# A change to a kernel

A Trainium2 kernel in Tile. Each change is traced through the code before it is run; then its result is given, and at the end why.

## The inputs

From the reference program:

~~~python
D_MODEL = 1024
BATCH = 1
SEQ = 2048
DEPTH = 1
CHUNK = 64
N_META = 16
D_CONV = D_MODEL // 2
N_SB_HEADS = 8
SB_HEAD_DIM = 64
D_SB = N_SB_HEADS * SB_HEAD_DIM
D_MIX = D_CONV + D_SB
CONV_WIDTH = 31
Q_BLOCK = 128
D_IN_PROJ = 3 * D_CONV + 4 * D_SB
RMS_EPS = 1e-6
LN_EPS = 1e-5
kernel_name = "hymba_conformer_stickbreaking_trunk"
_drawn_inputs = setup_inputs
def setup_inputs(seed: int = 0) -> dict:
    key = jax.random.key(seed)
    ks = jax.random.split(key, 12)
    f32 = jnp.float32
    nrm = lambda k, shape, s: jax.random.normal(k, shape, f32) * s
    return {
        "x": nrm(ks[0], (BATCH, SEQ, D_MODEL), 1.0),
        "meta_tokens": nrm(ks[1], (N_META, D_MODEL), 1.0),
        "pre_norm_g": 1.0 + nrm(ks[2], (DEPTH, D_MODEL), 0.02),
        "post_norm_g": 1.0 + nrm(ks[3], (DEPTH, D_MODEL), 0.02),
        "w_in": nrm(ks[4], (DEPTH, D_MODEL, D_IN_PROJ), D_MODEL ** -0.5),
        "conv_w": nrm(ks[5], (DEPTH, CONV_WIDTH, D_CONV), CONV_WIDTH ** -0.5),
        "conv_b": nrm(ks[6], (DEPTH, D_CONV), 0.02),
        "conv_ln_g": 1.0 + nrm(ks[7], (DEPTH, D_CONV), 0.02),
        "conv_ln_b": nrm(ks[8], (DEPTH, D_CONV), 0.02),
        "w_pw2": nrm(ks[9], (DEPTH, D_CONV, D_CONV), D_CONV ** -0.5),
        "b_pw2": nrm(ks[10], (DEPTH, D_CONV), 0.02),
        "w_out": nrm(ks[11], (DEPTH, D_MIX, D_MODEL), D_MIX ** -0.5),
    }
def setup_inputs(seed=0):
    import zlib
    import numpy as np
    out = dict(_drawn_inputs(seed))
    spreads = {}
    factors = {'post_norm_g': 4.248,
     'conv_b': 3.023,
     'conv_ln_g': 4.783,
     'conv_ln_b': 5.923,
     'b_pw2': 3.341}
    for name, (base, spread) in spreads.items():
        noise = np.random.default_rng([zlib.crc32(name.encode()), seed]).standard_normal(out[name].shape)
        drawn = base * np.exp(spread * noise) if base else spread * noise
        out[name] = __import__('jax').numpy.asarray(drawn.astype(out[name].dtype))
    for name, factor in factors.items():
        out[name] = (out[name] * factor).astype(out[name].dtype)
    return out
~~~

## The kernel

This version passes the check below. Lines that stand in the diff are not repeated here, as marked.

~~~python
# ... lines 1 to 4 stand in the diff
from concourse import mybir
from concourse._compat import with_exitstack
from concourse.masks import make_identity
F32 = mybir.dt.float32
F32R = mybir.dt.float32r
BF16 = mybir.dt.bfloat16
AF = mybir.ActivationFunctionType
ALU = mybir.AluOpType
PSUM = bass.MemoryType.PSUM
DRAM = bass.MemoryType.DRAM
P = 128
D = 1024
KD = D // P
SEQ = 2048
NM = 16
TC = 512
NCH = SEQ // TC
NTB = TC // P
CC = 512
NJ = CC // P
NH = 8
HD = 64
CW = 31
HIST = CW - 1
# ... lines 29 to 34 stand in the diff
    nc = tc.nc
    const = ctx.enter_context(tc.tile_pool(name="const", bufs=1))
    sb = ctx.enter_context(tc.tile_pool(name="sb", bufs=1))
    ps = ctx.enter_context(tc.tile_pool(name="ps", bufs=1, space=PSUM))
    dr = ctx.enter_context(tc.tile_pool(name="dr", bufs=1, space=DRAM))
    def T(tag, shape, bufs, dt=F32):
        return sb.tile(shape, dt, tag=tag, name=tag, bufs=bufs)
    def PT(tag, shape, bufs=2):
        return ps.tile(shape, F32, tag=tag, name=tag, bufs=bufs)
    ident = const.tile([P, P], F32, name="ident")
    make_identity(nc, ident)
    cp = const.tile([P, NJ * CW + KD + 4 * NJ], F32, name="cp")
    nc.sync.dma_start(cp, cpack)
    cw = cp[:, 0 : NJ * CW].rearrange("p (j w) -> p j w", w=CW)
    o = NJ * CW
    preg = cp[:, o : o + KD]
    o += KD
    convb = cp[:, o : o + NJ]
# ... lines 53 to 80 stand in the diff
    sscr = dr.tile([NCH, NJ, P, TC], F32, name="sscr")
# ... lines 82 to 184 stand in the diff
                nc.scalar.activation(sgb[:, o : o + n], pt, AF.Sigmoid)
            def ev_a(pt, o, n):
# ... lines 187 to 218 stand in the diff
                    nc.tensor.transpose(
# ... lines 220 to 257 stand in the diff
            acc = T("acc", [P, TC], 4)
            nc.vector.tensor_scalar(
                acc, ct[j][:, 0:TC], cw[:, j, 0:1], convb[:, j : j + 1], op0=ALU.mult, op1=ALU.add
            )
            for w in range(1, CW):
                nc.vector.scalar_tensor_tensor(
                    acc, ct[j][:, w : w + TC], cw[:, j, w : w + 1], acc, op0=ALU.mult, op1=ALU.add
                )
            accs.append(acc)
        return accs
    def conv_tail(c, accs, mixc):
# ... lines 269 to 291 stand in the diff
            for tb in range(NTB):
                nc.tensor.transpose(
# ... lines 294 to 333 stand in the diff
                    nc.sync.dma_start(
# ... lines 335 to 493 stand in the diff
    def merge(main, mw, fill, fw):
        dm = df = 0.0
        am = af = True
        while am or af:
            if am and (not af or dm * fw <= df * mw):
                try:
                    dm += next(main)
                except StopIteration:
                    am = False
            else:
                try:
                    df += next(fill)
# ... lines 506 to 542 stand in the diff
    f = {n: np.asarray(a) for n, a in inputs.items()}
    cols = lambda a: a.reshape(-1, P).T
    cw = f["conv_w"][0].T.reshape(NJ, P, CW).transpose(1, 0, 2).reshape(P, NJ * CW)
    arrays = {
        "x": np.ascontiguousarray(f["x"][0]),
        "meta": np.ascontiguousarray(f["meta_tokens"]),
        "cpack": np.ascontiguousarray(
            np.concatenate(
                [cw, cols(f["pre_norm_g"])]
                + [cols(f[n]) for n in ("conv_b", "conv_ln_g", "conv_ln_b", "b_pw2")],
                axis=1,
            )
        ),
        "post_g": np.ascontiguousarray(f["post_norm_g"]),
        "w_in": np.ascontiguousarray(f["w_in"][0]),
        "w_pw2": np.ascontiguousarray(f["w_pw2"][0]),
        "w_out": np.ascontiguousarray(f["w_out"][0]),
    }
    nc = _bacc.Bacc("TRN2", target_bir_lowering=False, num_devices=1)
    aps = {
        n: nc.dram_tensor(n, a.shape, F32, kind="ExternalInput").ap() for n, a in arrays.items()
    }
    out = nc.dram_tensor("out", (SEQ, D), F32, kind="ExternalOutput").ap()
    with tile.TileContext(nc) as tc:
        trunk(tc, out=out, **aps)
    res = _run(nc, [arrays], core_ids=[0])
    return res.results[0]["out"].reshape(1, SEQ, D)
~~~

## The check

Each version is built for the chip and then run in the instruction-level simulator with its race detector on. The run must end, and the outputs must be finite and agree with the reference within bounds. A version can fail by a data race, a semaphore race, a deadlock, NaN or inf, wrong values, a read of memory that it has not written, or a refusal by the build. The simulator fills memory that was never written with NaN and refuses most reads of bytes that still belong to an earlier tile. Tile gives a tile its slot at its first write; tiles of one tag take their slots in the order in which the code first writes them, while other ready work may be reordered; a deadlock over slots is found when the kernel is built.

## Change 1, to the kernel above

~~~diff
--- before.py
+++ after.py
@@ -1,4 +1,4 @@
-from contextlib import ExitStack, nullcontext
+from contextlib import ExitStack
 import numpy as np
 import concourse.bass as bass
 import concourse.tile as tile
@@ -29,6 +29,7 @@
 NPROJ = 3584
 MS = NM + 1
 SCALE = HD ** -0.5
+EV, WR, WH, BE, PR = 7, 2, 4, 8, 5
 G_A, G_B, G_CG, G_Q, G_K, G_V, G_SG = (4 * i for i in range(7))
 @with_exitstack
 def trunk(ctx: ExitStack, tc: tile.TileContext, x, meta, cpack, post_g, w_in, w_pw2, w_out, out):
@@ -53,28 +54,30 @@
     lng = cp[:, o + NJ : o + 2 * NJ]
     lnb = cp[:, o + 2 * NJ : o + 3 * NJ]
     bpw = cp[:, o + 3 * NJ : o + 4 * NJ]
-    postg = const.tile([P, D], F32, name="postg")
-    nc.sync.dma_start(postg, post_g.to_broadcast([P, D]))
     nhalf = const.tile([P, 1], F32, name="nhalf")
     nc.gpsimd.memset(nhalf, -0.5)
-    tri = const.tile([P, TC], F32, name="tri")
+    tri = const.tile([P, P], F32, name="tri")
     nc.gpsimd.memset(tri, 0.0)
     zero = nc.gpsimd.to_reg(0.0)
     one = nc.gpsimd.to_reg(1.0)
     nc.gpsimd.affine_select(
-        tri[:, TC - P : TC], tri[:, TC - P : TC], pattern=[[-1, P]],
-        compare_op=ALU.is_gt, fill=one, base=0, channel_multiplier=1,
+        tri, tri, pattern=[[-1, P]], compare_op=ALU.is_gt, fill=one, base=0, channel_multiplier=1
     )
+    zcol = const.tile([P, 1], F32, name="zcol")
+    nc.gpsimd.memset(zcol, 0.0)
     vm = const.tile([P, 2, NJ, P], F32R, name="vm")
-    nc.gpsimd.memset(vm.bitcast(F32), 0.0)
-    kmeta = const.tile([P, NH, NM], F32R, name="kmeta")
+    km = const.tile([P, 2, NJ, 2 * NM], F32R, name="km")
+    zt = const.tile([P, TC], F32, name="zt")
     cm = const.tile([P, NTB, NH, MS], F32, name="cm")
-    nc.gpsimd.memset(cm, 0.0)
     sgm = const.tile([P, NTB, NH, MS], F32, name="sgm")
-    nc.gpsimd.memset(sgm, 0.0)
     ct = [const.tile([P, HIST + TC], F32, name=f"ct{j}") for j in range(NJ)]
-    for j in range(NJ):
-        nc.gpsimd.memset(ct[j][:, 0 : HIST - NM], 0.0)
+    def clear():
+        for j in range(NJ):
+            nc.gpsimd.memset(ct[j][:, 0 : HIST - NM], 0.0)
+        nc.gpsimd.memset(km.bitcast(F32), 0.0)
+        nc.gpsimd.memset(vm.bitcast(F32), 0.0)
+        nc.gpsimd.memset(cm, 0.0)
+        nc.gpsimd.memset(sgm, 0.0)
     kscr = dr.tile([NH, 2, HD, NM + SEQ], F32, name="kscr")
     qscr = dr.tile([NH, 2, HD, NM + SEQ], F32, name="qscr")
     vscr = dr.tile([NJ, NM + SEQ, 2 * P], F32, name="vscr")
@@ -82,103 +85,160 @@
     gscr = dr.tile([NCH, NJ, P, TC], F32, name="gscr")
     uh = sb.tile([P, KD, NM + TC], F32R, name="uh")
     ul = sb.tile([P, KD, NM + TC], F32R, name="ul")
-    after = {}
-    def behind(what):
-        return tc.issue_after(after[what].ins) if what in after else nullcontext()
     def rstd_of(acc, n, eps, rows=P):
         v = T("st1", [P, 1], 8)
         nc.gpsimd.tensor_scalar(v[:rows], acc[:rows], 1.0 / n, eps, op0=ALU.mult, op1=ALU.add)
         r = T("st2", [P, 1], 8)
         nc.gpsimd.tensor_tensor(r[:rows], v[:rows], nhalf[:rows], op=ALU.pow)
         return r
-    def slab(w, n0, nk):
-        hs, ls = [], []
-        for k0 in range(0, nk, 4):
-            raw = T("wr", [P, 4, P], 2)
-            nc.sync.dma_start(
-                raw, w[k0 * P : (k0 + 4) * P, n0 : n0 + P].rearrange("(k p) n -> p k n", p=P)
-            )
-            hi = T("wh", [P, 4, P], 3, F32R)
-            nc.scalar.activation(hi, raw, AF.Copy)
-            lo = T("wl", [P, 4, P], 3, F32R)
-            nc.gpsimd.tensor_tensor(lo, raw, hi.bitcast(F32), op=ALU.subtract)
-            hs.append(hi)
-            ls.append(lo)
-        return hs, ls
+    def ev():
+        return T("ev", [P, NM + TC], EV)
+    def sumsq(t, rows=P):
+        junk = T("ev", [P, D], EV, BF16)
+        acc = T("st0", [P, 1], 8)
+        nc.scalar.activation(junk[:rows], t, AF.Square, accum_out=acc[:rows])
+        return acc
+    def split(y, hi, lo):
+        nc.scalar.activation(hi, y, AF.Copy)
+        nc.gpsimd.tensor_tensor(lo, y, hi.bitcast(F32), op=ALU.subtract)
+    def specs():
+        def proj_specs():
+            for j in range(NJ):
+                yield w_in, (G_B + j) * P, KD
+                yield w_in, (G_A + j) * P, KD
+            for g in (G_K, G_V, G_Q, G_SG):
+                for j in range(NJ):
+                    yield w_in, (g + j) * P, KD
+        def out_specs():
+            for n in range(KD):
+                yield w_out, n * P, KD
+        yield from proj_specs()
+        for c in range(NCH):
+            if c > 0:
+                yield from out_specs()
+            for j in range(NJ):
+                yield w_in, (G_CG + j) * P, KD
+                yield w_pw2, j * P, NJ
+            if c + 1 < NCH:
+                yield from proj_specs()
+        yield from out_specs()
+    def slabs():
+        for w, n0, nk in specs():
+            parts = []
+            for k0 in range(0, nk, 4):
+                raw = T("wr", [P, 4, P], WR)
+                nc.sync.dma_start(
+                    raw,
+                    w[k0 * P : (k0 + 4) * P, n0 : n0 + P].rearrange("(k p) n -> p k n", p=P),
+                )
+                hi = T("wh", [P, 4, P], WH, F32R)
+                lo = T("wl", [P, 4, P], WH, F32R)
+                split(raw, hi, lo)
+                parts.append((hi, lo))
+            yield (w, n0), parts
+    slab_iter = slabs()
+    ready = [next(slab_iter)]
+    def weights(w, n0):
+        key, parts = ready.pop()
+        assert key[0] is w and key[1] == n0
+        nxt = next(slab_iter, None)
+        if nxt is not None:
+            ready.append(nxt)
+        return parts
     def mm3(pt, w, mh, ml, nk):
-        hs, ls = w
         for k in range(nk):
-            h, l = hs[k // 4][:, k % 4, :], ls[k // 4][:, k % 4, :]
+            h, l = (t[:, k % 4, :] for t in w[k // 4])
             nc.tensor.matmul(pt, h, mh(k), start=(k == 0), stop=False)
             nc.tensor.matmul(pt, h, ml(k), start=False, stop=False)
-            last = nc.tensor.matmul(pt, l, mh(k), start=False, stop=(k == nk - 1))
-        return last
+            nc.tensor.matmul(pt, l, mh(k), start=False, stop=(k == nk - 1))
+            if k % 2 and k < nk - 1:
+                yield 1.32
     def segs(c, with_meta):
         if c == 0 and with_meta:
             h = (NM + TC) // 2
             return [(0, h), (h, h)]
         return [(NM, TC)]
+    def meta_in():
+        m = T("tok", [P, NTB, D], 1)[:NM, 0]
+        nc.sync.dma_start(m, meta)
+        r = rstd_of(sumsq(m, NM), D, 1e-6, NM)
+        nc.vector.tensor_scalar(m, m, r[:NM], None, op0=ALU.mult)
+        pt = PT("T", [P, KD, NM])
+        for k in range(KD):
+            nc.tensor.transpose(pt[:, k, :], m[:, k * P : (k + 1) * P], ident[:NM, :NM])
+        for k in range(KD):
+            g = preg[:, k : k + 1]
+            nc.scalar.activation(uh[:, k, 0:NM], pt[:, k, :], AF.Copy, scale=g)
+            nc.vector.scalar_tensor_tensor(
+                ul[:, k, 0:NM], pt[:, k, :], g, uh[:, k, 0:NM].bitcast(F32),
+                op0=ALU.mult, op1=ALU.subtract,
+            )
     def norm_in(c):
         if c == 0:
-            m = T("tok", [P, D], 5)
-            nc.sync.dma_start(m[:NM], meta)
-            junk = T("junk", [P, D], 1, BF16)
-            acc = T("st0", [P, 1], 8)
-            nc.scalar.activation(junk[:NM], m[:NM], AF.Square, accum_out=acc[:NM])
-            r = rstd_of(acc, D, 1e-6, NM)
-            nc.vector.tensor_scalar(m[:NM], m[:NM], r[:NM], None, op0=ALU.mult)
-            pt = PT("T", [P, KD, NM])
-            for k in range(KD):
-                nc.tensor.transpose(pt[:, k, :], m[:NM, k * P : (k + 1) * P], ident[:NM, :NM])
-            for k in range(KD):
-                g = preg[:, k : k + 1]
-                nc.scalar.activation(uh[:, k, 0:NM], pt[:, k, :], AF.Copy, scale=g)
-                nc.vector.scalar_tensor_tensor(
-                    ul[:, k, 0:NM], pt[:, k, :], g, uh[:, k, 0:NM].bitcast(F32),
-                    op0=ALU.mult, op1=ALU.subtract,
-                )
-        xs = []
+            meta_in()
+        xs = T("tok", [P, NTB, D], 1)
         for tb in range(NTB):
-            t = T("tok", [P, D], 5)
+            t = xs[:, tb]
             nc.sync.dma_start(t, x[c * TC + tb * P : c * TC + (tb + 1) * P, :])
-            junk = T("junk", [P, D], 1, BF16)
-            acc = T("st0", [P, 1], 8)
-            nc.scalar.activation(junk, t, AF.Square, accum_out=acc)
-            r = rstd_of(acc, D, 1e-6)
+            r = rstd_of(sumsq(t), D, 1e-6)
             nc.vector.tensor_scalar(t, t, r, None, op0=ALU.mult)
-            xs.append(t)
-        yield 2
+        return xs
+    def turn_in(c, load):
+        xs = load[c]
         for k in range(KD):
             pt = PT("T", [P, TC])
-            with behind("proj"):
-                for tb in range(NTB):
-                    nc.tensor.transpose(
-                        pt[:, tb * P : (tb + 1) * P], xs[tb][:, k * P : (k + 1) * P], ident
-                    )
+            for tb in range(NTB):
+                nc.tensor.transpose(
+                    pt[:, tb * P : (tb + 1) * P], xs[:, tb, k * P : (k + 1) * P], ident
+                )
             g = preg[:, k : k + 1]
             nc.scalar.activation(uh[:, k, NM:], pt, AF.Copy, scale=g)
             nc.vector.scalar_tensor_tensor(
                 ul[:, k, NM:], pt, g, uh[:, k, NM:].bitcast(F32), op0=ALU.mult, op1=ALU.subtract
             )
-            yield 0.5
+            yield 0.43
     def proj(c, g, evac, with_meta):
-        w = slab(w_in, g * P, KD)
+        w = weights(w_in, g * P)
         for o, n in segs(c, with_meta):
             pt = PT("mm", [P, TC])
-            last = mm3(
+            yield from mm3(
                 pt[:, :n], w,
                 lambda k: uh[:, k, o : o + n], lambda k: ul[:, k, o : o + n], KD,
             )
             evac(pt[:, :n], o, n)
-        after["proj"] = last
-    def silu_to(pt, dst, n):
-        sg = T("ev", [P, TC], 4)
-        nc.scalar.activation(sg[:, :n], pt, AF.Sigmoid)
-        nc.vector.tensor_tensor(dst, pt, sg[:, :n], op=ALU.mult)
+            yield 1.32
+    def qk_proj(c, g, scr, with_meta):
+        for j in range(NJ):
+            o0 = 0 if (with_meta and c == 0) else NM
+            hi = T("ehl", [P, NM + TC], 3, F32R)
+            lo = T("ehl", [P, NM + TC], 3, F32R)
+            def ev_qk(pt, o, n):
+                nc.scalar.activation(hi[:, o : o + n], pt, AF.Copy)
+                nc.vector.tensor_tensor(
+                    lo[:, o : o + n], pt, hi[:, o : o + n].bitcast(F32), op=ALU.subtract
+                )
+            yield from proj(c, g + j, ev_qk, with_meta)
+            for i, t in ((0, hi), (1, lo)):
+                nc.sync.dma_start(
+                    scr[2 * j : 2 * j + 2, i, :, c * TC + o0 : (c + 1) * TC + NM],
+                    t[:, o0:].bitcast(F32),
+                )
+            if g == G_Q:
+                later.append(lambda hi=hi, lo=lo, j=j: meta_scores(j, hi, lo))
+                if j:
+                    later.pop(0)()
+                    yield 0.66
+    def meta_scores(j, hi, lo):
+        pt = PT("mm", [P, TC])
+        zp = pt[: 2 * NM]
+        nc.tensor.matmul(zp, km[:, 0, j, :], hi[:, NM:], start=True, stop=False)
+        nc.tensor.matmul(zp, km[:, 0, j, :], lo[:, NM:], start=False, stop=False)
+        nc.tensor.matmul(zp, km[:, 1, j, :], hi[:, NM:], start=False, stop=True)
+        nc.scalar.activation(zt[2 * j * NM : 2 * (j + 1) * NM], zp, AF.Copy)
     def in_proj(c):
         base = HIST - NM
         for j in range(NJ):
-            sgb = T("e528", [P, NM + TC], 2)
+            sgb = ev()
             if c > 0:
                 nc.vector.tensor_copy(ct[j][:, 0:HIST], ct[j][:, TC : TC + HIST])
             def ev_b(pt, o, n):
@@ -187,32 +247,14 @@
                 nc.vector.tensor_tensor(
                     ct[j][:, base + o : base + o + n], pt, sgb[:, o : o + n], op=ALU.mult
                 )
-            proj(c, G_B + j, ev_b, True)
-            yield 5.3
-            proj(c, G_A + j, ev_a, True)
-            yield 5.3
-        for g, scr, wm in ((G_Q, qscr, False), (G_K, kscr, True)):
-            for j in range(NJ):
-                o0 = 0 if (wm and c == 0) else NM
-                hi = T("ehl", [P, NM + TC], 3, F32R)
-                lo = T("ehl", [P, NM + TC], 3, F32R)
-                def ev_qk(pt, o, n):
-                    nc.scalar.activation(hi[:, o : o + n], pt, AF.Copy)
-                    nc.vector.tensor_tensor(
-                        lo[:, o : o + n], pt, hi[:, o : o + n].bitcast(F32), op=ALU.subtract
-                    )
-                proj(c, g + j, ev_qk, wm)
-                for i, t in ((0, hi), (1, lo)):
-                    nc.sync.dma_start(
-                        scr[2 * j : 2 * j + 2, i, :, c * TC + o0 : (c + 1) * TC + NM],
-                        t[:, o0:].bitcast(F32),
-                    )
-                yield 5.3
-        for j in range(NJ):
-            vt = T("e528", [P, NM + TC], 2)
+            yield from proj(c, G_B + j, ev_b, True)
+            yield from proj(c, G_A + j, ev_a, True)
+        yield from qk_proj(c, G_K, kscr, True)
+        for j in range(NJ):
+            vt = ev()
             def ev_v(pt, o, n):
                 nc.scalar.activation(vt[:, o : o + n], pt, AF.Copy)
-            proj(c, G_V + j, ev_v, True)
+            yield from proj(c, G_V + j, ev_v, True)
             def split_v(src, rows, t0, nb):
                 pt = PT("T", [P, NTB, 2, HD])
                 for b in range(nb):
@@ -220,38 +262,51 @@
                         pt[:rows, b].rearrange("p h d -> p (h d)"),
                         src[:, b * rows : (b + 1) * rows], ident,
                     )
-                vv = T("vv", [P, NTB, 4, HD], 1, F32R)
-                hi, lo = vv[:rows, 0:nb, 0::3, :], vv[:rows, 0:nb, 1:3, :]
-                nc.scalar.activation(hi, pt[:rows, 0:nb], AF.Copy)
-                nc.vector.tensor_tensor(lo, pt[:rows, 0:nb], hi.bitcast(F32), op=ALU.subtract)
-                nc.sync.dma_start(
-                    vscr[j, t0 : t0 + nb * rows, :].rearrange("(b p) d -> p b d", p=rows),
-                    vv[:rows, 0:nb].rearrange("p b k d -> p b (k d)").bitcast(F32),
-                )
+                for b in range(0, nb, 2):
+                    n = min(2, nb - b)
+                    vv = T("ehl", [P, 2, 4, HD], 3, F32R)
+                    hi, lo = vv[:rows, 0:n, 0::3, :], vv[:rows, 0:n, 1:3, :]
+                    src = pt[:rows, b : b + n]
+                    nc.scalar.activation(hi, src, AF.Copy)
+                    nc.vector.tensor_tensor(lo, src, hi.bitcast(F32), op=ALU.subtract)
+                    t1 = t0 + b * rows
+                    nc.sync.dma_start(
+                        vscr[j, t1 : t1 + n * rows, :].rearrange("(b p) d -> p b d", p=rows),
+                        vv[:rows, 0:n].rearrange("p b k d -> p b (k d)").bitcast(F32),
+                    )
             if c == 0:
                 split_v(vt[:, 0:NM], NM, 0, 1)
-            split_v(vt[:, NM:], P, NM + c * TC, NTB)
-            yield 5.8
+            later.append(lambda vt=vt, f=split_v: f(vt[:, NM:], P, NM + c * TC, NTB))
+            if j:
+                later.pop(0)()
+                yield 0.43
         if c == 0:
-            nc.sync.dma_start(
-                kmeta.bitcast(F32), kscr[:, :, :, 0:NM].rearrange("h l d s -> (l d) h s")
-            )
+            while later:
+                later.pop(0)()
             for h in range(NH):
-                e = h % 2
+                e, j = h % 2, h // 2
+                rows = slice(e * HD, (e + 1) * HD)
                 for i in range(2):
+                    nc.sync.dma_start(
+                        km[rows, i, j, e * NM : (e + 1) * NM].bitcast(F32), kscr[h, i, :, 0:NM]
+                    )
                     blk = (0 if i == 0 else 1) if e == 0 else (3 if i == 0 else 2)
                     nc.sync.dma_start(
-                        vm[h * NM : (h + 1) * NM, i, h // 2, e * HD : (e + 1) * HD].bitcast(F32),
-                        vscr[h // 2, 0:NM, blk * HD : (blk + 1) * HD],
+                        vm[h * NM : (h + 1) * NM, i, j, rows].bitcast(F32),
+                        vscr[j, 0:NM, blk * HD : (blk + 1) * HD],
                     )
+        yield from qk_proj(c, G_Q, qscr, False)
         for j in range(NJ):
             def ev_g(pt, o, n):
-                sg = T("ev", [P, TC], 4)
+                sg = ev()[:, :TC]
                 nc.scalar.activation(sg, pt, AF.Sigmoid)
                 nc.vector.tensor_tensor(sg, pt, sg, op=ALU.mult)
                 nc.sync.dma_start(gscr[c, j], sg)
-            proj(c, G_SG + j, ev_g, False)
-            yield 5.3
+            yield from proj(c, G_SG + j, ev_g, False)
+            if later:
+                later.pop(0)()
+                yield 0.43
+    later = []
     def conv(c):
         accs = []
         for j in range(NJ):
@@ -269,23 +324,20 @@
         xh = []
         for tb in range(NTB):
             pt = PT("T", [P, CC])
-            with behind("out"):
-                for j in range(NJ):
-                    nc.tensor.transpose(
-                        pt[:, j * P : (j + 1) * P], accs[j][:, tb * P : (tb + 1) * P], ident
-                    )
+            for j in range(NJ):
+                nc.tensor.transpose(
+                    pt[:, j * P : (j + 1) * P], accs[j][:, tb * P : (tb + 1) * P], ident
+                )
             st = T("bst", [P, 6], 4)
             nc.vector.bn_stats(st, pt)
             mv = T("bmv", [P, 2], 4)
             nc.vector.bn_aggr(mv, st)
-            v = T("st1", [P, 1], 8)
-            nc.gpsimd.tensor_scalar(v, mv[:, 1:2], 1.0, 1e-5, op0=ALU.mult, op1=ALU.add)
-            r = T("st2", [P, 1], 8)
-            nc.gpsimd.tensor_tensor(r, v, nhalf, op=ALU.pow)
+            r = rstd_of(mv[:, 1:2], 1, 1e-5)
             xt = T("mixc", [P, CC], 8)
-            nc.vector.tensor_scalar(xt, pt, mv[:, 0:1], r, op0=ALU.subtract, op1=ALU.mult)
+            nc.vector.tensor_scalar(xt, pt, mv[:, 0:1], None, op0=ALU.subtract)
+            nc.vector.tensor_scalar(xt, xt, r, None, op0=ALU.mult)
             xh.append(xt)
-            yield 0.5
+            yield 0.43
         sw = []
         for j in range(NJ):
             pt = PT("T", [P, TC])
@@ -294,40 +346,37 @@
                     pt[:, tb * P : (tb + 1) * P], xh[tb][:, j * P : (j + 1) * P], ident
                 )
             g, b = lng[:, j : j + 1], lnb[:, j : j + 1]
-            y = T("ev", [P, TC], 4)
+            sg = ev()[:, :TC]
+            nc.scalar.activation(sg, pt, AF.Sigmoid, scale=g, bias=b)
+            y = ev()[:, :TC]
             nc.vector.tensor_scalar(y, pt, g, b, op0=ALU.mult, op1=ALU.add)
-            sg = T("ev", [P, TC], 4)
-            nc.scalar.activation(sg, pt, AF.Sigmoid, scale=g, bias=b)
             nc.gpsimd.tensor_tensor(y, y, sg, op=ALU.mult)
             hi = T("mixs", [P, TC], 8, F32R)
-            nc.scalar.activation(hi, y, AF.Copy)
             lo = T("mixs", [P, TC], 8, F32R)
-            nc.gpsimd.tensor_tensor(lo, y, hi.bitcast(F32), op=ALU.subtract)
+            split(y, hi, lo)
             sw.append((hi, lo))
-            yield 0.5
-        for j in range(NJ):
-            gate = T("ev", [P, TC], 4)
+            yield 0.43
+        for j in range(NJ):
+            gate = ev()[:, :TC]
             def ev_g(pt, o, n):
-                silu_to(pt, gate, n)
-            proj(c, G_CG + j, ev_g, False)
-            yield 5.3
-            w = slab(w_pw2, j * P, NJ)
+                nc.scalar.activation(gate, pt, AF.Sigmoid)
+                nc.vector.tensor_tensor(gate, pt, gate, op=ALU.mult)
+            yield from proj(c, G_CG + j, ev_g, False)
+            w = weights(w_pw2, j * P)
             pt = PT("mm", [P, TC])
-            mm3(pt, w, lambda k: sw[k][0], lambda k: sw[k][1], NJ)
-            y = T("ev", [P, TC], 4)
+            yield from mm3(pt, w, lambda k: sw[k][0], lambda k: sw[k][1], NJ)
+            y = ev()[:, :TC]
             nc.vector.scalar_tensor_tensor(
                 y, pt, bpw[:, j : j + 1], gate, op0=ALU.add, op1=ALU.mult
             )
             hi = T("mixc", [P, TC], 8, F32R)
-            nc.scalar.activation(hi, y, AF.Copy)
             lo = T("mixc", [P, TC], 8, F32R)
-            nc.gpsimd.tensor_tensor(lo, y, hi.bitcast(F32), op=ALU.subtract)
+            split(y, hi, lo)
             mixc.append((hi, lo))
-            yield 2.7
+            yield 1.32
     def attention(c, mixs):
-        zm = T("zm", [P, NTB, NH, NM], 1)
-        for h in range(NH):
-            e = h % 2
+        heads = {}
+        def load_q(h):
             q2 = T("q2", [P, 2, TC], 2, F32R)
             for i in range(2):
                 for half in range(2):
@@ -335,159 +384,216 @@
                         q2[half * HD : (half + 1) * HD, i, :].bitcast(F32),
                         qscr[h, i, :, NM + c * TC : NM + (c + 1) * TC],
                     )
-            av = PT("av", [P, TC])
-            prev = [None] * NTB
-            for kc in range(c, -1, -1):
-                diag = kc == c
-                s0 = NM + kc * TC
-                kk = T("kk", [P, TC], 2, F32R)
-                nc.sync.dma_start(
-                    kk.bitcast(F32), kscr[h, :, :, s0 : s0 + TC].rearrange("l d s -> (l d) s")
-                )
-                vv = T("vk", [P, NTB, P], 2, F32R)
-                nc.sync.dma_start(
-                    vv.bitcast(F32),
-                    vscr[h // 2, s0 : s0 + TC, e * P : (e + 1) * P].rearrange(
-                        "(b p) d -> p b d", p=P
-                    ),
-                )
-                aa = []
-                for r in range(NTB):
-                    wd = P * (r + 1) if diag else TC
-                    wz = max(wd, 256)
-                    z = PT("z", [P, TC])
-                    for i in range(2):
-                        nc.tensor.matmul(
-                            z[:, :wz], q2[:, i, r * P : (r + 1) * P], kk[:, :wz],
-                            start=(i == 0), stop=(i == 1),
-                        )
-                    a = T("beta", [P, TC], 6)
-                    nc.scalar.activation(a[:, :wd], z[:, :wd], AF.Sigmoid, scale=SCALE)
-                    nc.scalar.activation(z[:, :wd], z[:, :wd], AF.Sigmoid, scale=-SCALE)
-                    pr = T("pr", [P, TC + 1], 5)
-                    if diag:
-                        nc.vector.tensor_tensor_scan(
-                            pr[:, 0:wd][:, ::-1], z[:, :wd][:, ::-1],
-                            tri[:, TC - wd :][:, ::-1], 1.0, op0=ALU.mult, op1=ALU.max,
-                        )
-                        nc.gpsimd.affine_select(
-                            a[:, wd - P : wd], a[:, wd - P : wd], pattern=[[-1, P]],
-                            compare_op=ALU.is_gt, fill=zero, base=0, channel_multiplier=1,
-                        )
-                        nc.gpsimd.tensor_tensor(
-                            a[:, : wd - 1], a[:, : wd - 1], pr[:, 1:wd], op=ALU.mult
-                        )
-                    else:
-                        nc.gpsimd.tensor_copy(pr[:, TC : TC + 1], prev[r][:, 0:1])
-                        nc.vector.tensor_tensor_scan(
-                            pr[:, 0:TC][:, ::-1], z[:, ::-1],
-                            tri[:, 0:1].to_broadcast([P, TC]), prev[r][:, 0:1],
-                            op0=ALU.mult, op1=ALU.max,
-                        )
-                        nc.gpsimd.tensor_tensor(a, a, pr[:, 1 : TC + 1], op=ALU.mult)
-                    prev[r] = pr
-                    aa.append(a)
-                for b in range(NTB):
-                    r0 = b if diag else 0
-                    pt = PT("T", [P, TC])
-                    for r in range(r0, NTB):
-                        nc.tensor.transpose(
-                            pt[:, r * P : (r + 1) * P], aa[r][:, b * P : (b + 1) * P], ident
-                        )
-                    ah = T("ah", [P, TC], 2, F32R)
-                    nc.scalar.activation(ah[:, r0 * P :], pt[:, r0 * P :], AF.Copy)
-                    al = T("al", [P, TC], 2, F32R)
-                    nc.vector.tensor_tensor(
-                        al[:, r0 * P :], pt[:, r0 * P :], ah[:, r0 * P :].bitcast(F32),
-                        op=ALU.subtract,
+            heads[h] = dict(q2=q2, prev=[None] * NTB)
+        def load_k(h, kc):
+            s0 = NM + kc * TC
+            kk = T("kk", [P, TC], 2, F32R)
+            nc.sync.dma_start(
+                kk.bitcast(F32), kscr[h, :, :, s0 : s0 + TC].rearrange("l d s -> (l d) s")
+            )
+            return kk
+        def load_v(h, kc):
+            s0, e = NM + kc * TC, h % 2
+            vk = T("vk", [P, NTB, P], 2, F32R)
+            nc.sync.dma_start(
+                vk.bitcast(F32),
+                vscr[h // 2, s0 : s0 + TC, e * P : (e + 1) * P].rearrange(
+                    "(b p) d -> p b d", p=P
+                ),
+            )
+            return vk
+        def weigh(u, r):
+            h, kc, diag, kk = u["h"], u["kc"], u["diag"], u["kk"]
+            hd = heads[h]
+            prev = hd["prev"]
+            wd = P * (r + 1) if diag else TC
+            wz = max(wd, 256)
+            z = PT("z", [P, TC])
+            for i in range(2):
+                nc.tensor.matmul(
+                    z[:, :wz], hd["q2"][:, i, r * P : (r + 1) * P], kk[:, :wz],
+                    start=(i == 0), stop=(i == 1),
+                )
+            a = T("beta", [P, TC], BE)
+            nc.scalar.activation(a[:, :wd], z[:, :wd], AF.Sigmoid, scale=SCALE)
+            nc.scalar.activation(z[:, :wd], z[:, :wd], AF.Sigmoid, scale=-SCALE)
+            pr = T("pr", [P, TC + 1], PR)
+            if diag:
+                d0 = wd - P
+                nc.vector.tensor_tensor_scan(
+                    pr[:, d0:wd][:, ::-1], z[:, d0:wd][:, ::-1], tri[:, ::-1], 1.0,
+                    op0=ALU.mult, op1=ALU.max,
+                )
+                if d0:
+                    nc.vector.tensor_tensor_scan(
+                        pr[:, 0:d0][:, ::-1], z[:, 0:d0][:, ::-1],
+                        zcol.to_broadcast([P, d0]), pr[:, d0 : d0 + 1],
+                        op0=ALU.mult, op1=ALU.max,
                     )
-                    last = kc == 0 and b == NTB - 1
-                    first = diag and b == 0
-                    nc.tensor.matmul(
-                        av[:, r0 * P :], vv[:, b, :], ah[:, r0 * P :], start=first, stop=False
-                    )
-                    nc.tensor.matmul(
-                        av[:, r0 * P :], vv[:, b, :], al[:, r0 * P :], start=False, stop=last
-                    )
-                yield 3.5 if diag else 5.2
-            zp = PT("z", [P, NTB, NM])
-            for r in range(NTB):
-                for i in range(2):
-                    nc.tensor.matmul(
-                        zp[:, r, :], q2[:, i, r * P : (r + 1) * P], kmeta[:, h, :],
-                        start=(i == 0), stop=(i == 1),
-                    )
-                nc.gpsimd.tensor_copy(cm[:, r, h, NM : NM + 1], prev[r][:, 0:1])
-            nc.vector.tensor_copy(zm[:, :, h, :], zp)
-            m, l = e * HD, (1 - e) * HD
-            tmp = T("ev", [P, TC], 4)
+                nc.gpsimd.affine_select(
+                    a[:, wd - P : wd], a[:, wd - P : wd], pattern=[[-1, P]],
+                    compare_op=ALU.is_gt, fill=zero, base=0, channel_multiplier=1,
+                )
+                nc.gpsimd.tensor_tensor(
+                    a[:, : wd - 1], a[:, : wd - 1], pr[:, 1:wd], op=ALU.mult
+                )
+            else:
+                nc.gpsimd.tensor_copy(pr[:, TC : TC + 1], prev[r][:, 0:1])
+                nc.vector.tensor_tensor_scan(
+                    pr[:, 0:TC][:, ::-1], z[:, ::-1],
+                    zcol.to_broadcast([P, TC]), prev[r][:, 0:1],
+                    op0=ALU.mult, op1=ALU.max,
+                )
+                nc.gpsimd.tensor_tensor(a, a, pr[:, 1 : TC + 1], op=ALU.mult)
+            prev[r] = pr
+            u["a"].append(a)
+            if kc == 0:
+                nc.gpsimd.tensor_copy(cm[:, r, h, NM : NM + 1], pr[:, 0:1])
+        def flip(u, b):
+            r0 = b if u["diag"] else 0
+            pt = PT("T", [P, TC])
+            for r in range(r0, NTB):
+                nc.tensor.transpose(
+                    pt[:, r * P : (r + 1) * P], u["a"][r][:, b * P : (b + 1) * P], ident
+                )
+            ah = T("ah", [P, TC], 3, F32R)
+            nc.scalar.activation(ah[:, r0 * P :], pt[:, r0 * P :], AF.Copy)
+            al = T("al", [P, TC], 3, F32R)
+            nc.vector.tensor_tensor(
+                al[:, r0 * P :], pt[:, r0 * P :], ah[:, r0 * P :].bitcast(F32), op=ALU.subtract
+            )
+            u["at"].append((ah, al))
+        def gather(u, b):
+            r0 = b if u["diag"] else 0
+            ah, al = u["at"][b]
+            if u["diag"] and b == 0:
+                heads[u["h"]]["av"] = PT("av", [P, TC])
+            av = heads[u["h"]]["av"]
+            first = u["diag"] and b == 0
+            last = u["kc"] == 0 and b == NTB - 1
+            v = u["vk"][:, b, :]
+            nc.tensor.matmul(av[:, r0 * P :], v, ah[:, r0 * P :], start=first, stop=False)
+            nc.tensor.matmul(av[:, r0 * P :], v, al[:, r0 * P :], start=False, stop=last)
+            if last:
+                finish(u["h"])
+        def finish(h):
+            m = (h % 2) * HD
+            l = HD - m
+            av = heads[h]["av"]
+            tmp = ev()[:, :TC]
             nc.scalar.activation(tmp[m : m + HD], av[l : l + HD], AF.Copy)
             nc.vector.tensor_tensor(tmp[m : m + HD], av[m : m + HD], tmp[m : m + HD], op=ALU.add)
             nc.sync.dma_start(sscr[c, h // 2, m : m + HD], tmp[m : m + HD])
-            yield 0.5
-        bm = T("beta", [P, NTB, NH, NM], 6)
+            del heads[h]
+        order = [(h, kc) for h in range(NH) for kc in range(c, -1, -1)]
+        load_q(0)
+        kk = load_k(*order[0])
+        done = None
+        pend = []
+        for i in range(len(order) + 1):
+            u = None
+            if i < len(order):
+                h, kc = order[i]
+                u = dict(h=h, kc=kc, diag=kc == c, kk=kk, vk=load_v(h, kc), a=[], at=[])
+                if i + 1 < len(order):
+                    if order[i + 1][0] != h:
+                        load_q(h + 1)
+                    kk = load_k(*order[i + 1])
+            for b in range(NTB):
+                w = 0.0
+                if u:
+                    weigh(u, b)
+                    w += 0.3 if u["diag"] else 0.44
+                if len(pend) > 1:
+                    gather(*pend.pop(0))
+                    w += 0.44
+                if done:
+                    flip(done, b)
+                    pend.append((done, b))
+                    w += 0.43
+                yield w
+            if i == 0:
+                pt = PT("T", [P, NTB, NH, NM])
+                for r in range(NTB):
+                    nc.tensor.transpose(
+                        pt[:, r].rearrange("p h s -> p (h s)"), zt[:, r * P : (r + 1) * P], ident
+                    )
+                nc.vector.tensor_copy(sgm[:, :, :, 0:NM], pt)
+                yield 0.5
+            done = u
+        for p in pend:
+            gather(*p)
+        bm = T("beta", [P, NTB, NH, NM], BE)
+        zm = sgm[:, :, :, 0:NM]
         nc.scalar.activation(bm, zm, AF.Sigmoid, scale=SCALE)
-        nc.scalar.activation(sgm[:, :, :, 0:NM], zm, AF.Sigmoid, scale=-SCALE)
-        pm = T("pr", [P, NTB, NH, MS], 5)
+        nc.scalar.activation(zm, zm, AF.Sigmoid, scale=-SCALE)
+        pm = T("pr", [P, NTB, NH, MS], PR)
         fl = lambda t: t.rearrange("p r h s -> p (r h s)")[:, ::-1]
         nc.vector.tensor_tensor_scan(
             fl(pm), fl(sgm), fl(cm), 0.0, op0=ALU.mult, op1=ALU.max
         )
         nc.gpsimd.tensor_tensor(bm, bm, pm[:, :, :, 1:], op=ALU.mult)
+        yield 0.0
         pt = PT("T", [P, TC])
         for r in range(NTB):
             nc.tensor.transpose(
                 pt[:, r * P : (r + 1) * P], bm[:, r].rearrange("p h s -> p (h s)"), ident
             )
-        ah = T("ah", [P, TC], 2, F32R)
+        ah = T("ah", [P, TC], 3, F32R)
         nc.scalar.activation(ah, pt, AF.Copy)
-        al = T("al", [P, TC], 2, F32R)
+        al = T("al", [P, TC], 3, F32R)
         nc.vector.tensor_tensor(al, pt, ah.bitcast(F32), op=ALU.subtract)
         for j in range(NJ):
-            gt = T("ev", [P, TC], 4)
+            gt = ev()[:, :TC]
             nc.sync.dma_start(gt, gscr[c, j])
-            sr = T("ev", [P, TC], 4)
+            sr = ev()[:, :TC]
             nc.sync.dma_start(sr, sscr[c, j])
             pj = PT("av", [P, TC])
             nc.tensor.matmul(pj, vm[:, 0, j, :], ah, start=True, stop=False)
             nc.tensor.matmul(pj, vm[:, 0, j, :], al, start=False, stop=False)
             nc.tensor.matmul(pj, vm[:, 1, j, :], ah, start=False, stop=True)
-            y = T("ev", [P, TC], 4)
-            nc.vector.tensor_tensor(y, pj, sr, op=ALU.add)
-            nc.vector.tensor_tensor(y, y, gt, op=ALU.mult)
+            nc.vector.tensor_tensor(sr, pj, sr, op=ALU.add)
+            nc.vector.tensor_tensor(sr, sr, gt, op=ALU.mult)
             hi = T("mixs", [P, TC], 8, F32R)
-            nc.scalar.activation(hi, y, AF.Copy)
             lo = T("mixs", [P, TC], 8, F32R)
-            nc.gpsimd.tensor_tensor(lo, y, hi.bitcast(F32), op=ALU.subtract)
+            split(sr, hi, lo)
             mixs.append((hi, lo))
-        yield 3
+            yield 0.66
     def out_proj(c, mixc, mixs):
         mix = mixc + mixs
-        ys = [T("tok", [P, D], 5) for _ in range(NTB)]
+        y = T("tok", [P, NTB, D], 1)
+        def turn(n, ot):
+            pt = PT("T", [P, NTB, P])
+            for tb in range(NTB):
+                nc.tensor.transpose(pt[:, tb, :], ot[:, tb * P : (tb + 1) * P], ident)
+            nc.scalar.activation(y[:, :, n * P : (n + 1) * P], pt, AF.Copy)
+        before = None
         for n in range(KD):
-            w = slab(w_out, n * P, KD)
+            w = weights(w_out, n * P)
             pt = PT("mm", [P, TC])
-            after["out"] = mm3(pt, w, lambda k: mix[k][0], lambda k: mix[k][1], KD)
-            ot = T("ev", [P, TC], 4)
+            yield from mm3(pt, w, lambda k: mix[k][0], lambda k: mix[k][1], KD)
+            ot = ev()[:, :TC]
             nc.scalar.activation(ot, pt, AF.Copy)
-            p2 = PT("T", [P, NTB, P])
+            if before:
+                turn(*before)
+            before = n, ot
+            yield 1.75
+        turn(*before)
+        rs = [rstd_of(sumsq(y[:, tb]), D, 1e-6) for tb in range(NTB)]
+        for i in range(2):
+            cols = slice(i * 512, i * 512 + 512)
+            pg = ev()[:, :512]
+            nc.sync.dma_start(pg, post_g[:, cols].to_broadcast([P, 512]))
             for tb in range(NTB):
-                nc.tensor.transpose(p2[:, tb, :], ot[:, tb * P : (tb + 1) * P], ident)
-            for tb in range(NTB):
-                eng = nc.vector.tensor_copy if tb % 2 else nc.scalar.copy
-                eng(ys[tb][:, n * P : (n + 1) * P], p2[:, tb, :])
-            yield 5.7
-        for tb in range(NTB):
-            xr = T("tok", [P, D], 5)
-            nc.sync.dma_start(xr, x[c * TC + tb * P : c * TC + (tb + 1) * P, :])
-            junk = T("junk", [P, D], 1, BF16)
-            acc = T("st0", [P, 1], 8)
-            nc.scalar.activation(junk, ys[tb], AF.Square, accum_out=acc)
-            r = rstd_of(acc, D, 1e-6)
-            nc.vector.scalar_tensor_tensor(ys[tb], ys[tb], r, postg, op0=ALU.mult, op1=ALU.mult)
-            nc.gpsimd.tensor_tensor(xr, xr, ys[tb], op=ALU.add)
-            nc.sync.dma_start(out[c * TC + tb * P : c * TC + (tb + 1) * P, :], xr)
-            yield 0.2
+                rows = slice(c * TC + tb * P, c * TC + (tb + 1) * P)
+                t = y[:, tb, cols]
+                nc.vector.scalar_tensor_tensor(t, t, rs[tb], pg, op0=ALU.mult, op1=ALU.mult)
+                xr = ev()[:, :512]
+                nc.sync.dma_start(xr, x[rows, cols])
+                eng = nc.vector if c == NCH - 1 and tb % 2 else nc.gpsimd
+                eng.tensor_tensor(xr, xr, t, op=ALU.add)
+                nc.sync.dma_start(out[rows, cols], xr)
+            yield 0.1
     def chain(*gens):
         for g in gens:
             yield from g
@@ -506,37 +612,37 @@
                 except StopIteration:
                     af = False
     accs = {}
-    def do_conv(c):
-        accs[c] = conv(c)
-        return
-        yield
     mixc = [[] for _ in range(NCH)]
     mixs = [[] for _ in range(NCH)]
-    def project(c):
-        ip = in_proj(c)
-        yield from norm_in(c)
-        for _ in range(2 * NJ):
-            yield next(ip)
-        accs[c] = conv(c)
-        yield from ip
+    def prepare(c):
+        xs[c] = norm_in(c)
+        yield 0.0
     def tail(c):
         yield from conv_tail(c, accs[c], mixc[c])
-    for _ in project(0):
-        pass
-    for c in range(NCH):
-        fill, fw = [], 0.0
-        if c > 0:
-            fill.append(out_proj(c - 1, mixc[c - 1], mixs[c - 1]))
-            fw += 46
-        fill.append(tail(c))
-        fw += 36
-        if c + 1 < NCH:
-            fill.append(project(c + 1))
-            fw += 133
-        aw = NH * (0.5 + 3.5 + 5.2 * c) + 3
-        merge(attention(c, mixs[c]), aw, chain(*fill), fw)
-    for _ in out_proj(NCH - 1, mixc[-1], mixs[-1]):
-        pass
+    with tc.manual_schedule(engines={nc.tensor.engine}):
+        xs = {0: norm_in(0)}
+        clear()
+        for _ in chain(turn_in(0, xs), in_proj(0)):
+            pass
+        accs[0] = conv(0)
+        for c in range(NCH):
+            fill, fw = [], 0.0
+            if c > 0:
+                fill.append(out_proj(c - 1, mixc[c - 1], mixs[c - 1]))
+                fw += 46
+            if c + 1 < NCH:
+                fill.append(prepare(c + 1))
+            fill.append(tail(c))
+            fw += 36
+            if c + 1 < NCH:
+                fill += [turn_in(c + 1, xs), in_proj(c + 1)]
+                fw += 133
+            aw = NH * (0.5 + 3.5 + 5.2 * c) + 3
+            merge(attention(c, mixs[c]), aw, chain(*fill), fw)
+            if c + 1 < NCH:
+                accs[c + 1] = conv(c + 1)
+        for _ in out_proj(NCH - 1, mixc[-1], mixs[-1]):
+            pass
 def kernel(**inputs):
     import concourse.bacc as _bacc
     from concourse.bass_utils import run_bass_kernel_spmd as _run
~~~

### Trace

1. The hunks, in order.
- Imports and constants: `nullcontext` goes; EV, WR, WH, BE, PR = 7, 2, 4, 8, 5.
- Constants: `postg` and `kmeta` go; `tri` becomes [P, P]; `zcol`, `km`, `zt` are new; the memsets of `vm`, `cm`, `sgm` and `ct` move into `clear()`.
- Helpers: `ev()`, `sumsq`, `split`; a `specs`/`slabs`/`weights` prefetch on tags `wr`, `wh`, `wl`; `mm3` becomes a generator.
- `norm_in` splits into `meta_in`, `norm_in`, `turn_in`; tag `tok` becomes one [P, 4, D] slot.
- `qk_proj` and `meta_scores`: tags `ehl` (3) and `mm` (2), a list `later`, and `zt`. `in_proj` runs K, V, Q, SG; `split_v` takes its `vv` from `ehl` and its PSUM from `T`.
- `conv_tail`: tags `ev`, `mixc`, `mixs`.
- `attention`: pipelined over `weigh`, `flip`, `gather`; tags z, T, av, beta, pr, ah, al.
- `out_proj`: `y` on `tok`, gain slices on `ev`.
- Driver: `tc.manual_schedule(engines={nc.tensor.engine})`, merged generators.

2. SBUF space in bytes per partition, rounded to 32.
- Constants: ident 512, cp 608, nhalf 32, tri 512, zcol 32, vm 4096, km 1024, zt 2048, cm 2176, sgm 2176, ct 4 × 2176 = 8704; sum 21920.
- uh and ul: 33792.
- Tags: st0/st1/st2 768, ev 7 × 2112 = 14784, tok 16384, wr 4096, wh 8192, wl 8192, ehl 6336, acc 8192, bst and bmv 256, mixc 16384, mixs 16384, q2 8192, kk 4096, vk 4096, beta 16384, pr 5 × 2176 = 10880, ah and al 12288; sum 155904.
- Total 211616. The Trainium skill's SBUF page gives about 208 KiB usable. It fits by about 1,200. PSUM: T, mm, av, z at two banks each make 8, which is all of them.

3. Do the prefetched weights match their users? `specs` yields B0, A0, …, B3, A3, then K, V, Q, SG, and `in_proj` asks in that order. Per chunk come out (for c > 0), then CG j and pw2 j, then the next projection. The fill list is `out_proj(c-1)`, `prepare`, `tail(c)`, `turn_in`, `in_proj(c+1)`, run sequentially by `chain`. The assert holds. An 8-block slab takes two `wh` and two `wl` tiles; the current and next slabs fill four of four. The slab after that takes the slots of one whose matmuls were already issued. Closed.

4. Are `zt`, `km`, `sgm` and `cm` written before they are read? For c=0 `km` is cleared, then filled by DMA from `kscr` after K, and Q comes later. The four `meta_scores` write rows 0–31, 32–63, 64–95 and 96–127 of `zt`, so all 128 partitions are covered before `attention(0)` transposes them. `sgm` column 16 stays 0 from `clear()`, and `cm[..., NM]` is written at `kc == 0`. In the final scan the zero at s=16 drops the preceding state and `cm` reseeds it. Closed.

5. Is the split diagonal scan the same function? The last 128 columns scan with `tri`, seed 1.0; the rest with `zcol`, seeded by `pr[:, d0 : d0 + 1]`. The old scan had zeros in `tri` left of its last 128 columns. Equal.

6. Now the `ehl` slots with deferred readers. In `qk_proj` each j takes `hi` and `lo`, two of three slots. `later.append(lambda hi=hi, lo=lo, j=j: meta_scores(j, hi, lo))` puts off their last reader, and `if j: later.pop(0)()` runs one entry, not necessarily the newest.
Trip c=0: `while later: later.pop(0)()` empties the list before Q. At j=0, hi0 and lo0 take two slots and the list is [m0]. At j=1, hi1 takes the third slot and lo1 needs hi0's or lo0's. The pop after that projection is m0. Its `zp` takes the `mm` bank that pj0 (Q's PSUM tile for j=0) left, its matmuls read hi0 and lo0, the slots free, and lo1 is written. At j=2 the pop is m1, alike. So chunk 0 closes with the deferral one deep.

7. Is the list also empty before Q at c=1? In the V loop, j=0 appends v0 without a pop; j=1, 2, 3 pop v0, v1, v2. `[v3]` remains, and the drain stands under `if c == 0:`. So Q starts with `[v3]`.
- j=0: hi0 and lo0 written; list [v3, m0]; no pop.
- j=1: the projection goes into pj1; hi1 takes the third `ehl` slot; list [v3, m0, m1]; the pop is v3, not m0.
- j=2: the projection goes into pj2; list [m0, m1, m2]; now the pop is m0.
The deferral is two deep, while `ehl` has three slots.

8. Can m0 still get through? Its matmuls read hi0, lo0 and `km`, all available, and write `pt = PT("mm", [P, TC])`, which needs one of two `mm` banks.
- pj0 is evacuated by hi0 and lo0, so its bank goes to pj2.
- pj1 holds the other bank until `ev_qk` subtracts into lo1, since that instruction reads `pt`.
- lo1 needs an `ehl` slot. All three are held: hi0 and lo0 until m0 has read them, hi1 until m1 has.
- pj2 is read by the writes of hi2 and lo2, which come after lo1 (and v3's two `vv` tiles) in the `ehl` order. Its bank is held too.
Thus m0 waits for a bank from pj1 or pj2, both wait for lo1, and lo1 waits for hi0 or lo0, released only by m0. That is a closed cycle.

9. Does reordering open it? TensorE is in manual order, which places m0 after pj2's matmuls. On the other engines no ready work frees an `ehl` slot: the `kscr`/`qscr` DMAs are only one kind of reader, and a tile is released after all accessors. Even if pj2 were held back, m0's matmuls stand behind it in the manual order. v3's earlier `vv` predecessors in `ehl` were stored by DMA and are already free, and counting them adds no fourth slot. Attention steps interleaved by `merge` use z, T, av and SBUF tags other than `ehl`, so they release neither `mm` nor `ehl`. The cycle stands on every schedule.

10. Remaining places. `tok` has one slot: `out_proj(c-1)` finishes with `y` before `prepare(c + 1)` in the chain, and `turn_in` precedes the next `out_proj`. `acc`: `conv(c+1)` follows the merge, so `tail(c)` has already been issued. Sigmoid in place on z and `zm` has equal input and output patterns. `mixs`: the tail's tiles come well before attention's closing ones by the merge weights. No earlier fault appears.

11. Weighing: values, space and initialisation hold as far as the printed lines show. The one fault is the slot cycle in `in_proj(1)` between `ehl` (3) and `mm` (2), caused by v3 left at the head of `later`. It is certain and is found while the build allocates slots, before any simulation. The forecast is a deadlock.

Verdict before the run: it deadlocks (chance of passing: 5 in 100).

### Result

The version deadlocked.

~~~text
DeadlockException: Deadlock detected!
Tile vk_3843 (needed by I-3844, InstDMACopy from kernel.py::398) is waiting for a slot of tag 'vk' (without tag= or offset=, a tile's tag is its name) of pool 'sb' (bufs=2); all of that tag's slots are held by vk_3257, vk_3539.
Tile ehl_3727 (needed by I-3766, InstTensorTensor from kernel.py::217) is waiting for a slot of tag 'ehl' (without tag= or offset=, a tile's tag is its name) of pool 'sb' (bufs=3); all of that tag's slots are held by ehl_3661, ehl_3662, ehl_3726.
Tile kk_4423 (needed by I-4424, InstDMACopy from kernel.py::391) is waiting for a slot of tag 'kk' (without tag= or offset=, a tile's tag is its name) of pool 'sb' (bufs=2); all of that tag's slots are held by kk_3546, kk_4419.
Tile q2_4516 (needed by I-4517, InstDMACopy from kernel.py::383) is waiting for a slot of tag 'q2' (without tag= or offset=, a tile's tag is its name) of pool 'sb' (bufs=2); all of that tag's slots are held by q2_3541, q2_4414.
Tile mm_3869 (needed by I-3870, InstMatmult from kernel.py::234) is waiting for a slot of tag 'mm' (without tag= or offset=, a tile's tag is its name) of pool 'ps' (bufs=2); all of that tag's slots are held by mm_3740, mm_3816.
Tile wh_3950 (needed by I-3952, InstActivation from kernel.py::102) is waiting for a slot of tag 'wh' (without tag= or offset=, a tile's tag is its name) of pool 'sb' (bufs=4); all of that tag's slots are held by wh_3806, wh_3812, wh_3878, wh_3884.
Tile wr_4016 (needed by I-4017, InstDMACopy from kernel.py::130) is waiting for a slot of tag 'wr' (without tag= or offset=, a tile's tag is its name) of pool 'sb' (bufs=2); all of that tag's slots are held by wr_3948, wr_3954.
If the tiles on a line above must be live at the same time, raise bufs= for their tag or give some of them another tag.
  line 672, in kernel: with tile.TileContext(nc) as tc:
~~~

## Trying a fix

Steps 7 and 8 found this cycle: `ehl_3727` is lo1, held up by hi0, lo0 and hi1 (`ehl_3661`, `ehl_3662`, `ehl_3726`), and `mm_3869` is m0's bank behind `mm_3740` and `mm_3816`. The repair tried here empties `later` before Q in every chunk. A second slip also goes: deferred `split_v` reads the loop's later `j`.

~~~diff
--- before.py
+++ after.py
@@ -256,5 +256,5 @@
                 nc.scalar.activation(vt[:, o : o + n], pt, AF.Copy)
             yield from proj(c, G_V + j, ev_v, True)
-            def split_v(src, rows, t0, nb):
+            def split_v(src, rows, t0, nb, j=j):
                 pt = PT("T", [P, NTB, 2, HD])
                 for b in range(nb):
@@ -281,7 +281,7 @@
                 later.pop(0)()
                 yield 0.43
+        while later:
+            later.pop(0)()
         if c == 0:
-            while later:
-                later.pop(0)()
             for h in range(NH):
                 e, j = h % 2, h // 2
~~~

With v3 drained before Q, every chunk pops m0 right after the projection at j=1, while the bank of pj0 is free, so lo1 gets its slot as in chunk 0. Binding `j` sends v0 to `vscr[0]` instead of `vscr[1]`; otherwise `vscr[0]` would stay unwritten past the meta rows. No tile or byte is added. The remaining risk is a value fault or race that the deadlock hid, which weighs little against a pass. Chance of passing: 84 in 100.

The patched version passed the check.

The run confirms that emptying `later` before Q ends the deadlock and that the values agree; the patched version was not run on a chip. The patch cures the fault. From chunk 1 on, it issues v3's `split_v` before the first Q projection instead of after the second. Popping in `qk_proj` ahead of the append, whenever `later` holds an entry, is another place by the same count of slots. No run tested `j=j` alone, so that hunk is not proven separately.

## Why change 1 failed

The tiles of a tag share its `bufs` slots, and a slot comes free only when every accessor of its tile is done. So a reader put off through `later` must not wait, directly or through other tiles, for a tile that needs a slot only that reader can free. That rule comes from how Tile hands out slots, and the counts are in the code. Before the change nothing was deferred: once `lo` had been formed from `hi`, only their stores read the two tiles, and `split_v` was called inside its own iteration.

The second rule is Python's: a nested function reads an enclosing loop variable when it is called, not when it is queued. `f=split_v` binds the function but not the `j` inside it. The code shows this slip; no run showed it failing.

On a chip. The build stops while the instructions are being ordered, so no program exists and nothing reaches a chip.

The trace in hindsight. Steps 7 and 8 decided it, and they hold.

Step 11 is false in "The one fault is the slot cycle" and in "values, space and initialisation hold". v0 is popped after `j` has become 1, so it writes `vscr[1]`; v1 and v2 likewise go to `vscr[2]` and `vscr[3]`. `vscr[0]` from row NM on is never written, yet `load_v` reads it. Step 10's "No earlier fault appears" is false for the same reason, since these misplaced writes begin in chunk 0. The deadlock hid them: the build stopped before any value was computed. The patched version binds `j=j` in `split_v`, which changes no slot.

The space sum of 211616 recounts correctly, and the margin is about 1,200.

To carry over. When a change defers readers through a FIFO shared by several loops, count what is left in it at each loop's entry for the first and the later chunks, then compare the real delay with the `bufs` of every tag held. Also check that each deferred function which may run after its loop index has changed binds that index when it is queued.
